# A change to a kernel

A Trainium2 kernel in Tile. Each change is traced through the code before it is run; then its result is given, and at the end why.

## The inputs

From the reference program:

~~~python
D_MODEL = 1024
BATCH = 1
SEQ = 1024
DEPTH = 1
HEAD_DIM = 64
N_Q_HEADS = 8
N_KV_HEADS = 2
Q_PER_KV = N_Q_HEADS // N_KV_HEADS
ATTN_WIDTH = N_Q_HEADS * HEAD_DIM
KV_WIDTH = N_KV_HEADS * HEAD_DIM
WINDOW = 128
BLOCK = 128
N_BUCKETS = 32
MAX_DISTANCE = 128
SSM_HEAD_DIM = 64
SSM_HEADS = 8
SSM_GROUPS = 2
HEADS_PER_GROUP = SSM_HEADS // SSM_GROUPS
SSM_WIDTH = SSM_HEADS * SSM_HEAD_DIM
D_STATE = 128
CONV_K = 4
CHUNK = 128
XBC_WIDTH = SSM_WIDTH + 2 * SSM_GROUPS * D_STATE
MIX_WIDTH = ATTN_WIDTH + SSM_WIDTH
IN_WIDTH = ATTN_WIDTH + 2 * KV_WIDTH + SSM_WIDTH + XBC_WIDTH + SSM_HEADS
D_FF = -(-8 * D_MODEL // (3 * 256)) * 256
EPS = 1e-6
kernel_name = "hymba_swa_sink_ssd_adaln_block"
_first_inputs = setup_inputs
_narrow_inputs = setup_inputs
~~~

The reference program's inputs, by name, type and shape:

~~~text
x: float32 [1, 1024, 1024]
c: float32 [1, 1024]
ada_w: float32 [1, 1024, 6144]
ada_b: float32 [1, 6144]
norm1: float32 [1, 1024]
w_in: float32 [1, 1024, 2312]
conv_w: float32 [1, 4, 1024]
conv_b: float32 [1, 1024]
dt_bias: float32 [1, 8]
A_log: float32 [1, 8]
D_skip: float32 [1, 8]
sinks: float32 [1, 8]
attn_out_norm: float32 [1, 512]
ssm_out_norm: float32 [1, 512]
w_o: float32 [1, 1024, 1024]
norm2: float32 [1, 1024]
w_gate_up: float32 [1, 1024, 5632]
w_down: float32 [1, 2816, 1024]
rel_bias: float32 [32, 8]
final_norm: float32 [1024]
~~~

## The kernel

This version passes the check below. Lines that stand in the diff are not repeated here, as marked.

~~~python
from contextlib import ExitStack
import concourse.bass as bass
import concourse.tile as tile
from concourse import mybir
from concourse._compat import with_exitstack
F32 = mybir.dt.float32
F32R = mybir.dt.float32r
AF = mybir.ActivationFunctionType
ALU = mybir.AluOpType
AX = mybir.AxisListType
PSUM = bass.MemoryType.PSUM
DRAM = bass.MemoryType.DRAM
P = 128
D = 1024
KT = 8
NF = 22
# ... lines 17 to 27 stand in the diff
    nc = tc.nc
    PS = ctx.enter_context(tc.tile_pool(name="ps", bufs=4, space=PSUM))
    DR = ctx.enter_context(tc.tile_pool(name="dr", bufs=1, space=DRAM))
    p_main = ctx.enter_context(tc.tile_pool(name="p_main", bufs=1))
    FR = p_main.tile([P, FR_N], F32R, name="FR")
    FP = p_main.tile([P, FP_N], F32, name="FP")
    def view(t, kb, shape):
        o, n = int(kb * 256), 1
        for d in shape:
            n *= d
        v = t[:, o:o + n]
        if len(shape) == 2:
            v = v.rearrange("p (a b) -> p a b", a=shape[0])
        elif len(shape) == 3:
            v = v.rearrange("p (a b c) -> p a b c", a=shape[0], b=shape[1])
        return v
    class Ring:
        def __init__(self, slots):
            self.slots, self.i = slots, 0
        def __call__(self, shape):
            t, kb = self.slots[self.i % len(self.slots)]
            self.i += 1
            return view(t, kb, shape)
    def ring_at(t, kb, size, n):
        return Ring([(t, kb + size * i) for i in range(n)])
    def dma(out, in_):
        tc.keep_in_program_order(nc.sync.dma_start(out, in_))
    def mm_bank(name):
        return PS.tile([P, 512], F32, tag="mm", bufs=4, name=name)
    def sm_bank(name):
        return PS.tile([P, 512], F32, tag="sm", bufs=4, name=name)
    def sub(out, a, b):
        nc.vector.tensor_tensor(out=out, in0=a, in1=b, op=ALU.subtract)
    def mul(out, a, b):
        nc.vector.tensor_tensor(out=out, in0=a, in1=b, op=ALU.mult)
    def add(out, a, b):
        nc.vector.tensor_tensor(out=out, in0=a, in1=b, op=ALU.add)
    def split(h, l, raw):
        nc.scalar.copy(h, raw)
        sub(l, raw, h.bitcast(F32))
    def mm3(ps, lh, ll, rh, rl, first, last):
        nc.tensor.matmul(ps, lhsT=lh, rhs=rh, start=first, stop=False)
        nc.tensor.matmul(ps, lhsT=lh, rhs=rl, start=False, stop=False)
        nc.tensor.matmul(ps, lhsT=ll, rhs=rh, start=False, stop=last)
    off = [0]
    def M(n):
        off[0] += n
        assert off[0] <= FP_MISC
        return FP[:, off[0] - n:off[0]]
    rings = {}
    def ring(shape, tag, bufs):
        n = 1
        for d in shape:
            n *= d
        if tag not in rings:
            rings[tag] = [[M(n) for _ in range(bufs)], 0]
        r = rings[tag]
        r[1] += 1
        ap = r[0][(r[1] - 1) % bufs]
        return ap if len(shape) == 1 else ap.rearrange("p (a b) -> p a b", a=shape[0])
    p_f1 = ExitStack()
    FA = p_f1.enter_context(tc.tile_pool(name="p_f1a", bufs=1)).tile([P, FA_N], F32, name="FA")
    p_w = tc.tile_pool(name="p_w", bufs=1)
    WV = p_w.__enter__().tile([P, 4 * 1296], F32R, name="WV")
    raw_ring = ring_at(FP, FP_MISC / 256, 4, 3)
    ws_ring = ring_at(FR, 80, 8, 3)
# ... lines 94 to 109 stand in the diff
    def rstd_of(ss, n, name, count):
        r = ring([count], f"rstd{count}", 4)
        nc.vector.tensor_scalar(out=r, in0=ss, scalar1=1.0 / n, scalar2=EPS, op0=ALU.mult, op1=ALU.add)
        nc.gpsimd.tensor_tensor(out=r, in0=r, in1=mhalf[:, 0:count], op=ALU.pow)
        return r
    def load_norm_x(t):
        xt = xa_t[t]
        dma(xt, x[t * P:(t + 1) * P, :])
        return xt
    def norm_rows(xt, name):
        ss = ring([1], "ss1", 4)
        nc.scalar.activation(sq_full, xt, AF.Square, accum_out=ss)
        r = rstd_of(ss, D, "r_" + name, 1)
        nc.vector.tensor_scalar(out=xt, in0=xt, scalar1=r, scalar2=None, op0=ALU.mult)
    xa = [load_norm_x(t) for t in range(4)]
    ps = sm_bank("ps_prm")
    nc.tensor.transpose(ps[:, 0:120], prm_r, ident[0:120, 0:120])
    pt = M(120)
    nc.vector.tensor_copy(pt, ps[:, 0:120])
    cond = M(8)
    th8 = M(8)
    nc.scalar.activation(th8, pt[:, C_C:C_C + 8], AF.Tanh, scale=0.5)
    nc.vector.scalar_tensor_tensor(out=cond, in0=th8, scalar=1.0, in1=pt[:, C_C:C_C + 8], op0=ALU.add, op1=ALU.mult)
    nc.vector.tensor_scalar(out=cond, in0=cond, scalar1=0.5, scalar2=None, op0=ALU.mult)
    nc.vector.tensor_scalar(out=bcb[:, 16:24], in0=bcb[:, 16:24], scalar1=0.5, scalar2=None, op0=ALU.mult)
# ... lines 135 to 143 stand in the diff
    g1 = M(8)
    def gemv_cols(accs, sh, g, kt, norm_col, sec, banks):
        ps = banks(f"ps_gv{sec}_{kt}")
        nc.tensor.matmul(ps[:, 0:1], lhsT=accs[0], rhs=ones[:, 0:1], start=True, stop=True)
        nc.tensor.matmul(ps[:, 1:2], lhsT=accs[1], rhs=ones[:, 0:1], start=True, stop=True)
        cb = C_ADAB + 8 * sec + kt
        add(sh[:, kt:kt + 1], ps[:, 0:1], pt[:, cb:cb + 1])
        nc.vector.scalar_tensor_tensor(out=g[:, kt:kt + 1], in0=ps[:, 1:2], scalar=1.0, in1=pt[:, cb + 8:cb + 9], op0=ALU.add, op1=ALU.add)
        mul(g[:, kt:kt + 1], g[:, kt:kt + 1], pt[:, norm_col + kt:norm_col + kt + 1])
    def h_tile(h, xts, kt, sh, g, name, banks):
        ps = banks("ps_" + name)
        for i in range(4):
# ... lines 156 to 162 stand in the diff
        n = 1
        for d in shape:
            n *= d
        raw = raw_ring(shape)
        hl = ws_ring([2, n])
        h, l = hl[:, 0], hl[:, 1]
        if len(shape) == 2:
            h, l = (v.rearrange("p (a b) -> p a b", a=shape[0]) for v in (h, l))
        return raw, h, l
    def load_w(src, shape):
        raw, h, l = wtiles(shape)
        dma(raw, src)
        split(h, l, raw)
        return h, l
    acc5 = [sm_bank(f"qk0_{f}") for f in range(4)] + [mm_bank("qk0_4")]
    hts = [[], []]
# ... lines 179 to 192 stand in the diff
        for f in range(5):
            mm3(acc5[f], wh[:, f * P:(f + 1) * P], wl[:, f * P:(f + 1) * P], h[:, 0], h[:, 1], kt == 0, kt == KT - 1)
    qk = [view(FA, 56.25, [5, 512]), view(FA, 0, [5, 512])]
    for f in range(5):
        nc.scalar.copy(qk[0][:, f], acc5[f])
    xb = [load_norm_x(t) for t in range(4, 8)]
    for t in range(4):
        norm_rows(xb[t], f"xb{t}")
    for kt in range(KT):
        hts[1].append(h_tile(view(FR, 32 + 4 * kt, [2, 512]), xb, kt, sh1, g1, f"h1_{kt}", mm_bank))
    wv = []
    for kt in range(KT):
        raw = raw_ring([648])
        dma(raw, w_vz[kt])
        w2 = view(WV, 1296 / 256 * (kt - 4), [2, 648]) if kt >= 4 else view(FR, 64 + 5.0625 * kt if kt < 3 else 104, [2, 648])
        h, l = w2[:, 0], w2[:, 1]
        split(h, l, raw)
        wv.append((h, l))
    v_sb = [view(FA, 10 + 0.5 * t, [P]) for t in range(8)]
    gz_ring = ring_at(FA, 32, 2, 2)
    gz_d = [DR.tile([P, 512], F32, tag=f"gzd{t}", name=f"gzd{t}") for t in range(8)]
    dtr = M(64).rearrange("p (a b) -> p a b", a=8)
    def vz_tile(t):
        hb, o = hts[t // 4], (t % 4) * P
        pa, pb = mm_bank(f"vza{t}"), mm_bank(f"vzb{t}")
        for half, ps in ((0, pa), (1, pb)):
            c = slice(324 * half, 324 * half + 324)
            for kt in range(KT):
                hh, hl = hb[kt][:, 0, o:o + P], hb[kt][:, 1, o:o + P]
                mm3(ps[:, 0:324], hh, hl, wv[kt][0][:, c], wv[kt][1][:, c], kt == 0, kt == KT - 1)
        nc.scalar.copy(v_sb[t], pa[:, 0:P])
        gz = gz_ring([512])
        for ps, a, b, o2 in ((pa, 128, 324, 0), (pb, 0, 316, 196)):
            n = b - a
            th = th_ring([512])
            nc.scalar.activation(th[:, 0:n], ps[:, a:b], AF.Tanh, scale=0.5)
# ... lines 229 to 239 stand in the diff
        split(h, l, raw)
        ps = mm_bank(f"psqk1_{f}")
        fm_tile(1, h, l, ps)
        nc.scalar.copy(qk[1][:, f], ps)
    oh = view(FA, 44, [384])[0:32]
    nc.scalar.dma_start(oh, cst[0:32, K_OH:K_OH + 384])
    mk = view(FA, 45.5, [384])[0:8]
    nc.scalar.dma_start(mk, cst[0:8, K_MASK:K_MASK + 384])
    relt = M(8)[0:32]
# ... lines 249 to 256 stand in the diff
    nc.scalar.dma_start(gr, bass.AP(gd.tensor, gd.offset, [[0, P], [1, 3072]]))
    tb = view(FA, 36, [8, 256])
    nc.scalar.dma_start(tb, bass.AP(gr.tensor, gr.offset + 127, [[3071, P], [384, 8], [1, 256]]))
    p_w.__exit__(None, None, None)
# ... lines 261 to 267 stand in the diff
        for k in range(4):
            nc.tensor.transpose(ps[:, k * P:(k + 1) * P], yn[:, k * P:(k + 1) * P], ident)
        pv = ps.rearrange("p (k t) -> p k t", k=4)
        nc.scalar.copy(m[:, 0, :, o:o + P], pv)
        sub(m[:, 1, :, o:o + P], pv, m[:, 0, :, o:o + P].bitcast(F32))
    def attn(t):
        q, o = qk[t // 4], (t % 4) * P
        nk = 1 if t == 0 else 2
# ... lines 276 to 281 stand in the diff
            rows = slice(64 * g, 64 * g + 64)
            ks = [(q, 512 // 4 * (t % 4 - nk + 1), W)] if t % 4 >= nk - 1 else [(qk[t // 4 - 1], 384, P), (q, 0, P)]
            for u in range(2):
                c = 256 * u
                for src, k0, n in ks:
# ... lines 287 to 300 stand in the diff
        add(ds, ds, es)
        nc.vector.reciprocal(out=ds, in_=ds)
        pT = view(FB, 8, [8, 2, P])
        per = 4 // nk
        for j in range(0, 8, per):
            ps = sm_bank(f"pst{t}_{j}")
            for a in range(per):
                for b in range(nk):
                    c = (a * nk + b) * P
                    nc.tensor.transpose(ps[:, c:c + P], sc[:, j + a, ko + b * P:ko + (b + 1) * P], ident)
            nc.scalar.copy(pT[:, j:j + per, 0:nk], ps.rearrange("p (a b q) -> p a b q", a=per, b=nk))
        py = sm_bank(f"psy{t}")
        for h in range(8):
            g = h // 4
            for b in range(nk):
                tk = t - nk + 1 + b
                nc.tensor.matmul(py[:, h * 64:(h + 1) * 64], lhsT=pT[:, h, b], rhs=v_sb[tk][:, 64 * g:64 * g + 64], start=(b == 0), stop=(b == nk - 1))
# ... lines 318 to 326 stand in the diff
    xraw_ring = ring_at(FA, 52, 2.125, 2)
    xbc_sb = [[view(FA, 16 + 2 * f, [512]) for f in range(8)],
              [view(FA, 56.25 + 2 * f if f < 5 else 26 + 2 * f, [512]) for f in range(8)]]
    def xbc_tile(half, f):
        h, l = load_w(w_xbc[f], [KT, P])
        ps = mm_bank(f"psx{half}_{f}")
        fm_tile(half, h, l, ps)
        rw = xraw_ring([515])
        nc.vector.tensor_copy(rw[:, 0:3], halo[:, f])
        nc.scalar.copy(rw[:, 3:515], ps)
        if half == 0:
            nc.vector.tensor_copy(halo[:, f], rw[:, 512:515])
        y = xbc_sb[half][f]
        cw = lambda k: pt[:, C_CW + 8 * k + f:C_CW + 8 * k + f + 1]
        nc.vector.tensor_scalar(out=y, in0=rw[:, 0:512], scalar1=cw(0), scalar2=pt[:, C_CB + f:C_CB + f + 1], op0=ALU.mult, op1=ALU.add)
        for k in range(1, 4):
            nc.vector.scalar_tensor_tensor(out=y, in0=rw[:, k:k + 512], scalar=cw(k), in1=y, op0=ALU.mult, op1=ALU.add)
        th = th_ring([512])
        nc.scalar.activation(th, y, AF.Tanh, scale=0.5)
        nc.vector.scalar_tensor_tensor(out=y, in0=th, scalar=1.0, in1=y, op0=ALU.add, op1=ALU.mult)
    state = view(FA, 50, [512])
    def ssd_prep(half):
        x_ = dtr[:, 4 * half:4 * half + 4].rearrange("p a b -> p (a b)")
        w = ring([6, 32], "spw", 1)
        e, u, d, iz, ln, dt = (w[:, i] for i in range(6))
        nc.vector.scalar_tensor_tensor(out=e, in0=x_, scalar=-1.0, in1=x_, op0=ALU.mult, op1=ALU.max)
        nc.scalar.activation(e, e, AF.Exp, scale=-1.0)
        nc.vector.tensor_scalar(out=u, in0=e, scalar1=1.0, scalar2=None, op0=ALU.add)
        nc.scalar.activation(ln, u, AF.Ln)
        nc.vector.tensor_scalar(out=d, in0=u, scalar1=-1.0, scalar2=None, op0=ALU.add)
        nc.vector.tensor_scalar(out=iz, in0=d, scalar1=0.0, scalar2=None, op0=ALU.is_equal)
        add(ln, ln, iz)
        add(d, d, iz)
        nc.vector.reciprocal(out=d, in_=d)
        mul(ln, ln, d)
        mul(ln, ln, e)
        nc.vector.scalar_tensor_tensor(out=dt, in0=x_, scalar=0.0, in1=ln, op0=ALU.max, op1=ALU.add)
        s = ring([3, 32], "ssd_s", 2)
        dta, dth, dtd = s[:, 0], s[:, 1], s[:, 2]
        mul(dta.rearrange("p (a b) -> p a b", b=8), dt.rearrange("p (a b) -> p a b", b=8), aneg.unsqueeze(1).to_broadcast([P, 4, 8]))
        nc.vector.tensor_scalar(out=dth, in0=dt, scalar1=0.5, scalar2=None, op0=ALU.mult)
        ps = sm_bank(f"psc{half}")
        for i, m in enumerate((tri, ones, strict)):
            nc.tensor.matmul(ps[:, 32 * i:32 * i + 32], lhsT=m, rhs=dta, start=True, stop=True)
        ex = ring([3, 32], "ssd_e", 2)
# ... lines 372 to 405 stand in the diff
        mul(e4, e4, cb.unsqueeze(2).to_broadcast([P, 2, 4, P]))
        ps = sm_bank(f"xst{t}")
        for f in range(4):
            nc.tensor.transpose(ps[:, f * P:(f + 1) * P], xb_[f][:, o:o + P], ident)
        xs = view(FB, 6, [3, 512])
# ... lines 411 to 417 stand in the diff
            for g in range(2):
                nc.tensor.matmul(ps[:, 256 * g:256 * g + 256], lhsT=xb_[6 + g][:, o:o + P], rhs=state[:, 256 * g:256 * g + 256], start=True, stop=True)
            mul(hd(y), hd(ps), bch(ex[:, 0, hs]))
            add(y, y, xs[:, 0])
        ps = sm_bank(f"ydg{t}")
        for h in range(8):
            nc.tensor.matmul(ps[:, 64 * h:64 * h + 64], lhsT=E[:, h], rhs=xs[:, 1, 64 * h:64 * h + 64], start=True, stop=True)
        add(y, ps, y if t > 0 else xs[:, 0])
        gz = gz_ring([512])
        nc.scalar.dma_start(gz, gz_d[t])
        mul(y, y, gz)
        if t < 7:
            ps = sm_bank(f"st{t}")
            for g in range(2):
                nc.tensor.matmul(ps[:, 256 * g:256 * g + 256], lhsT=bt[:, g], rhs=xs[:, 2, 256 * g:256 * g + 256], start=True, stop=True)
# ... lines 433 to 465 stand in the diff
        xbc_tile(0, f)
    for t in range(4, 8):
        attn(t)
    prep = ssd_prep(0)
    for t in range(4):
# ... lines 471 to 487 stand in the diff
    hf_ring = ring_at(FA, 66.25, 2, 2)
    sq_full = view(FB, 12, [D])
    def out_proj(half):
        xr = []
        for t in range(4):
            r = view(FA, 16 + 4 * t, [D])
            dma(r, x[(4 * half + t) * P:(4 * half + t + 1) * P, :])
            xr.append(r)
        for e in range(2):
            banks = [mm_bank(f"wo{half}{e}{t}") for t in range(4)]
            for u in range(4):
                raw, h, l = wtiles([2, 512])
                dma(raw, w_o[e, u])
                for j in range(2):
                    nw = pt[:, C_AON + 2 * u + j:C_AON + 2 * u + j + 1]
                    nc.scalar.activation(h[:, j], raw[:, j], AF.Copy, scale=nw)
                    nc.vector.scalar_tensor_tensor(out=l[:, j], in0=raw[:, j], scalar=nw, in1=h[:, j].bitcast(F32), op0=ALU.mult, op1=ALU.subtract)
                for t in range(4):
                    m = mix[half][u // 2]
                    for j in range(2):
                        k = (2 * u + j) % 4
                        mm3(banks[t], m[:, 0, k, t * P:(t + 1) * P], m[:, 1, k, t * P:(t + 1) * P], h[:, j], l[:, j], u == 0 and j == 0, u == 3 and j == 1)
# ... lines 510 to 516 stand in the diff
        xn = []
        for t in range(4):
            ss = ring([1], "ss1", 4)
            nc.scalar.activation(sq_full, xr[t], AF.Square, accum_out=ss)
            r = rstd_of(ss, D, f"r2_{half}{t}", 1)
            n = xr[t]
            nc.vector.tensor_scalar(out=n, in0=xr[t], scalar1=r, scalar2=None, op0=ALU.mult)
            xn.append(n)
        for kt in range(KT):
            h_tile(h2[half][kt], xn, kt, sh2, g2, f"h2{half}_{kt}", sm_bank)
    act = {}
    def gate_up(f, half):
        pss = []
        for s in range(2):
            if half == 0 or f not in resident:
                h, l = load_w(w_gu[f + NF * s], [KT, P])
                resident[(f, s)] = (h, l)
            h, l = resident[(f, s)]
            ps = mm_bank(f"psgu{f}{s}{half}")
            for kt in range(KT):
                t = h2[half][kt]
                mm3(ps, h[:, kt], l[:, kt], t[:, 0], t[:, 1], kt == 0, kt == KT - 1)
            pss.append(ps)
        ah = act_slot(f, half)
        act[f, half] = ah
        sg = rb["sg"]([512])
        nc.scalar.activation(sg, pss[0], AF.Silu)
        mul(sg, sg, pss[1])
        nc.scalar.copy(ah[:, 0], sg)
        sub(ah[:, 1], sg, ah[:, 0].bitcast(F32))
    resident = {}
    wdn = {}
    rb = {"sg": ring_at(FB, 16, 2, 2)}
# ... lines 550 to 560 stand in the diff
        ps = mm_bank(name)
        for i, f in enumerate(fs):
            w = wdn[f, e]
            a, o = act[f, t // 4], (t % 4) * P
            mm3(ps, a[:, 0, o:o + P], a[:, 1, o:o + P], w[:, 0], w[:, 1], i == 0, i == len(fs) - 1)
        return ps
    out_proj(0)
# ... lines 568 to 581 stand in the diff
        gate_up(f, 1)
    gate2 = None
    for b, fs in enumerate(FBLOCKS):
        if b > 0:
            for f in fs:
                resident[f] = True
                gate_up(f, 0)
# ... lines 589 to 595 stand in the diff
            for e in range(2):
                load_dn(fs, e)
                for t in range(8):
                    ps = down_tile(fs, t, e, f"dn{b}{e}{t}")
                    es = slice(512 * e, 512 * e + 512)
                    if b == 0:
                        nc.scalar.copy(yacc[t][:, es], ps)
# ... lines 603 to 621 stand in the diff
                r = rstd_of(s1, D, f"rf{t}", 1)
                nc.vector.scalar_tensor_tensor(out=yacc[t], in0=yacc[t], scalar=r, in1=fnb, op0=ALU.mult, op1=ALU.mult)
                dma(out[t * P:(t + 1) * P, :], yacc[t])
def _constants():
    import numpy as np
    k = np.zeros((P, K_N), np.float32)
# ... lines 628 to 636 stand in the diff
    bucket = np.where(n < 16, n, np.minimum(large, 31)).astype(np.int32)
    ok = (dist >= 0) & (dist < 128)
    k[0:32, K_OH:K_OH + 384] = (np.arange(32)[:, None] == bucket[None, :]) & ok[None, :]
    k[0:8, K_MASK:K_MASK + 384] = np.where(ok, 0.0, NEG)[None, :]
    return k
def _layout(inputs):
    import numpy as np
    a = {k: np.asarray(v) for k, v in inputs.items()}
    o = {}
    o["x"] = a["x"].reshape(1024, D)
    ada = a["ada_w"][0].reshape(8, P, 6, 8, P)
    o["ada01"] = ada[:, :, 0:2].transpose(3, 1, 2, 0, 4)
    o["ada_rest"] = a["ada_w"][0].reshape(8, P, 6, D)[:, :, 2:].transpose(2, 0, 1, 3)
    w = a["w_in"][0]
    q = w[:, 0:512].reshape(D, 2, 4, 64).transpose(0, 2, 1, 3).reshape(D, 512)
    o["w_qk"] = np.concatenate([q, w[:, 512:640]], 1).reshape(8, P, 640)
    o["w_vz"] = np.concatenate([w[:, 640:1280], w[:, 2304:2312]], 1).reshape(8, P, 648)
    o["w_xbc"] = w[:, 1280:2304].reshape(8, P, 8, P).transpose(2, 1, 0, 3)
    o["w_o"] = a["w_o"][0].reshape(4, 2, P, 2, 512).transpose(3, 0, 2, 1, 4)
    o["w_gu"] = a["w_gate_up"][0].reshape(8, P, 44, P).transpose(2, 1, 0, 3)
    o["w_dn"] = a["w_down"][0]
    o["prm"] = np.concatenate([a[k].reshape(-1, P) for k in
                               ("c", "ada_b", "norm1", "norm2", "attn_out_norm", "ssm_out_norm", "conv_w", "conv_b")], 0)
    o["bc"] = np.concatenate([a[k].reshape(-1) for k in ("dt_bias", "A_log", "D_skip", "sinks")])
    o["rel"] = a["rel_bias"]
    o["adab_g"] = a["ada_b"].reshape(6, D)[[2, 5]]
    o["fnorm"] = a["final_norm"]
    o["cst"] = _constants()
    return {k: np.ascontiguousarray(v) for k, v in o.items()}
def kernel(**inputs):
    import concourse.bacc as bacc
    from concourse.bass_utils import run_bass_kernel_spmd
    arrays = _layout(inputs)
    nc = bacc.Bacc("TRN2", target_bir_lowering=False, num_devices=1, dynamic_dma_scratch_size=1024)
    args = [nc.dram_tensor(f"in_{k}", v.shape, mybir.dt.from_np(v.dtype), kind="ExternalInput").ap() for k, v in arrays.items()]
    args.append(nc.dram_tensor("out", (1024, D), F32, kind="ExternalOutput").ap())
    with tile.TileContext(nc) as tc:
        hymba_layer(tc, *args)
    r = run_bass_kernel_spmd(nc, [{f"in_{k}": v for k, v in arrays.items()}], core_ids=[0])
    return r.results[0]["out"].reshape(1, 1024, D)
~~~

## The check

Each version is built for the chip and then run in the instruction-level simulator with its race detector on. The run must end, and the outputs must be finite and agree with the reference within bounds. A version can fail by a data race, a semaphore race, a deadlock, NaN or inf, wrong values, a read of memory that it has not written, or a refusal by the build. The simulator fills memory that was never written with NaN and refuses most reads of bytes that still belong to an earlier tile. Tile gives a tile its slot at its first write; tiles of one tag take their slots in the order in which the code first writes them, while other ready work may be reordered; a deadlock over slots is found when the kernel is built.

## Change 1, to the kernel above

~~~diff
--- before.py
+++ after.py
@@ -17,11 +17,11 @@
 EPS = 1e-6
 NEG = -1e30
 C_C, C_ADAB, C_N1, C_N2, C_AON, C_SON, C_CW, C_CB = 0, 8, 56, 64, 72, 76, 80, 112
-K_ID, K_TRI, K_TRIQ, K_STR, K_ONE, K_OH, K_MASK = 0, 128, 256, 384, 512, 640, 1024
-K_N = 1408
-FP_MISC = 1792
-FR_N, FP_N, FA_N, FB_N, GR_N, GF_N = 113 * 256, FP_MISC + 3072, 70 * 256 + 64, 5184, 8192, 58 * 256
-FBLOCKS = [list(range(a, b)) for a, b in ((0, 4), (4, 8), (8, 12), (12, 16), (16, 20), (20, 22))]
+K_ID, K_TRI, K_STR, K_ONE, K_SEL, K_OH, K_MASK = 0, 128, 256, 384, 512, 524, 908
+K_N = 1292
+FP_MISC = 1728
+FR_N, FP_N, FA_N, FB_N, GR_N, GF_N = 113 * 256 + 128, FP_MISC + 3072, 70 * 256 + 64, 5184, 10240, 50 * 256
+FBLOCKS = [list(range(a, b)) for a, b in ((0, 4), (4, 6), (6, 10), (10, 14), (14, 18), (18, 22))]
 @with_exitstack
 def hymba_layer(ctx: ExitStack, tc: tile.TileContext, x, ada01, ada_rest, w_qk, w_vz, w_xbc,
                 w_o, w_gu, w_dn, prm, bc, rel, adab_g, fnorm, cst, out):
@@ -94,16 +94,16 @@
     xa_t = [view(FA, 4 * t, [D]) for t in range(8)]
     ada_ring = ring_at(FA, 32, 8, 2)
     hf_ring = ring_at(FA, 48, 2, 2)
-    gacc_ring = ring_at(FA, 52, 0.5, 4)
+    gacc_ring = ring_at(FA, 52, 1, 2)
     th_ring = ring_at(FA, 66.25, 2, 2)
     sq_full = view(FA, 66.25, [D])
     kc = M(K_OH)
-    prm_r = M(P)[0:120]
+    prm_r = view(FA, 52, [P])[0:120]
     nc.scalar.dma_start(prm_r, prm)
     nc.scalar.dma_start(kc, cst[:, 0:K_OH])
     bcb = M(32)
     nc.scalar.dma_start(bcb, bc.partition_broadcast(P))
-    ident, tri, triq = kc[:, K_ID:K_ID + P], kc[:, K_TRI:K_TRI + P], kc[:, K_TRIQ:K_TRIQ + P]
+    ident, tri = kc[:, K_ID:K_ID + P], kc[:, K_TRI:K_TRI + P]
     strict, ones = kc[:, K_STR:K_STR + P], kc[:, K_ONE:K_ONE + P]
     mhalf = M(8)
     nc.vector.memset(mhalf, -0.5)
@@ -135,9 +135,12 @@
     aneg = M(8)
     nc.scalar.activation(aneg, bcb[:, 8:16], AF.Exp)
     nc.vector.tensor_scalar(out=aneg, in0=aneg, scalar1=-1.0, scalar2=None, op0=ALU.mult)
+    aneg4 = M(32).rearrange("p (r h) -> p r h", r=4)
+    for r in range(4):
+        nc.vector.tensor_scalar(out=aneg4[:, r], in0=aneg, scalar1=1.0 if r < 2 else -1.0, scalar2=None, op0=ALU.mult)
+    sel = [kc[:, K_SEL + j:K_SEL + j + 1] for j in range(4)]
+    delta = kc[:, K_SEL + 4:K_SEL + 12]
     dtb, dskip, sinkb = bcb[:, 0:8], bcb[:, 16:24], bcb[:, 24:32]
-    strr = view(FR, 112, [P])
-    nc.vector.tensor_copy(strr, strict)
     for t in range(4):
         norm_rows(xa[t], f"xa{t}")
     sh1 = M(8)
@@ -156,7 +159,7 @@
             nc.tensor.transpose(ps[:, i * P:(i + 1) * P], xts[i][:, kt * P:(kt + 1) * P], ident)
         hf = hf_ring([512])
         nc.scalar.activation(hf, ps, AF.Identity, scale=g[:, kt:kt + 1], bias=sh[:, kt:kt + 1])
-        nc.vector.tensor_copy(h[:, 0], hf)
+        nc.scalar.copy(h[:, 0], hf)
         sub(h[:, 1], hf, h[:, 0].bitcast(F32))
         return h
     def wtiles(shape):
@@ -179,14 +182,11 @@
     for kt in range(KT):
         blk = ada_ring([2, 8, P])
         dma(blk, ada01[kt])
-        accs = []
-        for s in range(2):
-            a = gacc_ring([P])
-            nc.vector.tensor_scalar(out=a, in0=blk[:, s, 0], scalar1=cond[:, 0:1], scalar2=None, op0=ALU.mult)
-            for kk in range(1, 8):
-                nc.vector.scalar_tensor_tensor(out=a, in0=blk[:, s, kk], scalar=cond[:, kk:kk + 1], in1=a, op0=ALU.mult, op1=ALU.add)
-            accs.append(a)
-        gemv_cols(accs, sh1, g1, kt, C_N1, 0, mm_bank)
+        a = gacc_ring([2, P])
+        nc.vector.tensor_scalar(out=a, in0=blk[:, :, 0], scalar1=cond[:, 0:1], scalar2=None, op0=ALU.mult)
+        for kk in range(1, 8):
+            nc.vector.scalar_tensor_tensor(out=a, in0=blk[:, :, kk], scalar=cond[:, kk:kk + 1], in1=a, op0=ALU.mult, op1=ALU.add)
+        gemv_cols((a[:, 0], a[:, 1]), sh1, g1, kt, C_N1, 0, mm_bank)
         wh, wl = load_w(w_qk[kt], [640])
         h = h_tile(view(FR, 4 * kt, [2, 512]), xa, kt, sh1, g1, f"h0_{kt}", mm_bank)
         hts[0].append(h)
@@ -229,11 +229,38 @@
             nc.vector.scalar_tensor_tensor(out=gz[:, o2:o2 + n], in0=th[:, 0:n], scalar=1.0, in1=ps[:, a:b], op0=ALU.add, op1=ALU.mult)
         add(dtr[:, t], pb[:, 316:324], dtb)
         nc.scalar.dma_start(gz_d[t], gz)
-    for t in range(8):
-        vz_tile(t)
     def fm_tile(half, h, l, bank, kts=range(KT)):
         for kt in kts:
             mm3(bank, h[:, kt], l[:, kt], hts[half][kt][:, 0], hts[half][kt][:, 1], kt == 0, kt == KT - 1)
+    for t in range(4):
+        vz_tile(t)
+    def ada_row(sec, a):
+        for kk in range(8):
+            raw = raw_ring([D])
+            dma(raw, ada_rest[sec - 2, kk])
+            if kk == 0:
+                nc.vector.tensor_scalar(out=a, in0=raw, scalar1=cond[:, 0:1], scalar2=None, op0=ALU.mult)
+            else:
+                nc.vector.scalar_tensor_tensor(out=a, in0=raw, scalar=cond[:, kk:kk + 1], in1=a, op0=ALU.mult, op1=ALU.add)
+        return a
+    def gate(sec, g, a):
+        ada_row(sec, a)
+        row = raw_ring([D])[0:1]
+        dma(row, adab_g[(sec - 2) // 3:(sec - 2) // 3 + 1])
+        add(a[0:1], a[0:1], row)
+        for e in range(2):
+            ps = sm_bank(f"psg{sec}_{e}")
+            nc.tensor.matmul(ps, lhsT=ones, rhs=a[:, 512 * e:512 * e + 512], start=True, stop=True)
+            nc.scalar.copy(g[e], ps)
+    arow = [view(FA, 0, [D]), view(FA, 4, [D])]
+    gate1 = [view(FA, 14, [512]), view(FA, 48, [512])]
+    gate(2, gate1, arow[0])
+    sh2, g2 = M(8), M(8)
+    a3, a4 = ada_row(3, arow[1]), ada_row(4, arow[0])
+    for kt in range(KT):
+        gemv_cols((a3[:, kt * P:(kt + 1) * P], a4[:, kt * P:(kt + 1) * P]), sh2, g2, kt, C_N2, 3, sm_bank)
+    for t in range(4, 8):
+        vz_tile(t)
     for f in range(5):
         raw, h, l = wtiles([KT, P])
         dma(raw, w_qk.rearrange("k p f -> p k f")[:, :, f * P:(f + 1) * P])
@@ -249,8 +276,8 @@
     nc.scalar.dma_start(relt, rel)
     ps = sm_bank("ps_rel")
     nc.tensor.matmul(ps[0:8, 0:384], lhsT=relt, rhs=oh, start=True, stop=True)
-    grow = view(FA, 14, [384])[0:8]
-    add(grow, ps[0:8, 0:384], mk)
+    grow = view(FA, 52, [384])[0:8]
+    nc.vector.scalar_tensor_tensor(out=grow, in0=ps[0:8, 0:384], scalar=8.0, in1=mk, op0=ALU.mult, op1=ALU.add)
     gd = DR.tile([8, 384], F32, tag="gd", name="gd")
     nc.scalar.dma_start(gd, grow)
     gr = DR.tile([P, 3072], F32, tag="gr", name="gr")
@@ -261,7 +288,6 @@
     FB = p_f1.enter_context(tc.tile_pool(name="p_f1b", bufs=1)).tile([P, FB_N], F32, name="FB")
     mix = [[view(FR, 64, [2, 4, 512]), view(FR, 0, [2, 4, 512])], [view(FR, 16, [2, 4, 512]), view(FR, 32, [2, 4, 512])]]
     y_ring = ring_at(FA, 44, 2, 2)
-    sq_half = view(FA, 48, [512])
     def mix_out(yn, t, part, name):
         m, o = mix[t // 4][part], (t % 4) * P
         ps = sm_bank("psm_" + name)
@@ -276,6 +302,8 @@
         ko = P if t == 0 else 0
         W = nk * P
         sc = view(FB, 0, [8, 256])
+        st = ring([4, 8], "ast", 2)
+        negm, ds, es, mx = (st[:, j] for j in range(4))
         for j in range(4):
             ps = sm_bank(f"pss{t}_{j}")
             g = j % 2
@@ -287,14 +315,11 @@
                     nc.tensor.matmul(ps[:, c:c + n], lhsT=q[rows, 2 * (j // 2) + u, o:o + P], rhs=src[rows, 4, k0:k0 + n], start=True, stop=True)
                     c += n
             h0 = 4 * g + 2 * (j // 2)
-            pv = ps.rearrange("p (g k) -> p g k", g=2)[:, :, 0:W]
-            nc.vector.scalar_tensor_tensor(out=sc[:, h0:h0 + 2, ko:256], in0=pv, scalar=0.125, in1=tb[:, h0:h0 + 2, ko:256], op0=ALU.mult, op1=ALU.add)
-        st = ring([3, 8], "ast", 2)
-        negm, ds, es = st[:, 0], st[:, 1], st[:, 2]
-        nc.vector.tensor_reduce(out=negm, in_=sc[:, :, ko:256], axis=AX.X, op=ALU.max)
-        nc.vector.tensor_tensor(out=negm, in0=negm, in1=sinkb, op=ALU.max)
-        sub(es, sinkb, negm)
-        nc.vector.tensor_scalar(out=negm, in0=negm, scalar1=-1.0, scalar2=None, op0=ALU.mult)
+            for h in (h0, h0 + 1):
+                nc.vector.tensor_tensor_reduce(out=sc[:, h, ko:256], in0=ps[:, 256 * (h - h0):256 * (h - h0) + W], in1=tb[:, h, ko:256], scale=0.125,
+                                               scalar=sinkb[:, h:h + 1], op0=ALU.add, op1=ALU.max, accum_out=mx[:, h:h + 1])
+        sub(es, sinkb, mx)
+        nc.vector.tensor_scalar(out=negm, in0=mx, scalar1=-1.0, scalar2=None, op0=ALU.mult)
         nc.scalar.activation(es, es, AF.Exp)
         for h in range(8):
             nc.scalar.activation(sc[:, h, ko:256], sc[:, h, ko:256], AF.Exp, bias=negm[:, h:h + 1], accum_out=ds[:, h:h + 1])
@@ -318,9 +343,9 @@
         y = y_ring([512])
         mul(y.rearrange("p (h d) -> p h d", h=8), py.rearrange("p (h d) -> p h d", h=8), ds.unsqueeze(2).to_broadcast([P, 8, 64]))
         ss = ring([1], "ss1", 4)
-        nc.scalar.activation(sq_half, y, AF.Square, accum_out=ss)
+        nc.scalar.activation(view(FB, 14, [512]), y, AF.Square, accum_out=ss)
         r = rstd_of(ss, 512, f"ra{t}", 1)
-        nc.vector.tensor_scalar(out=y, in0=y, scalar1=r, scalar2=None, op0=ALU.mult)
+        nc.scalar.activation(y, y, AF.Copy, scale=r)
         mix_out(y, t, 0, f"a{t}")
     halo = M(24).rearrange("p (a b) -> p a b", a=8)
     nc.vector.memset(halo, 0.0)
@@ -372,34 +397,45 @@
         nc.scalar.activation(ex.rearrange("p a b -> p (a b)"), ps[:, 0:96], AF.Exp)
         nc.vector.tensor_scalar(out=ex[:, 0], in0=ex[:, 0], scalar1=0.5, scalar2=None, op0=ALU.mult)
         mul(dtd, dth, ex[:, 2])
-        hl = view(FR, 112.5 + 0.25 * half, [2, 32])
-        nc.vector.tensor_copy(hl[:, 0], dta)
-        sub(hl[:, 1], dta, hl[:, 0].bitcast(F32))
-        return s, ex, hl
+        dta4 = view(FB, 16, [4, 32])
+        mul(dta4.rearrange("p c (r h) -> p c r h", r=4), dt.rearrange("p (c h) -> p c h", h=8).unsqueeze(2).to_broadcast([P, 4, 4, 8]),
+            aneg4.unsqueeze(1).to_broadcast([P, 4, 4, 8]))
+        ps = sm_bank(f"pacs{half}")
+        nc.tensor.matmul(ps[:, 0:P], lhsT=dta4.rearrange("p c q -> p (c q)"), rhs=tri, start=True, stop=True)
+        zh = view(FR, 112, [P])
+        nc.scalar.copy(zh, ps[:, 0:P])
+        z = view(FB, 16.5, [P])
+        nc.vector.tensor_scalar(out=z, in0=ps[:, 0:P], scalar1=sel[1], scalar2=None, op0=ALU.mult)
+        nc.vector.scalar_tensor_tensor(out=z, in0=zh.bitcast(F32), scalar=sel[0], in1=z, op0=ALU.mult, op1=ALU.add)
+        vt = view(FR, 112.5 + 0.5 * half, [P])
+        nc.vector.tensor_scalar(out=vt, in0=z, scalar1=sel[3], scalar2=sel[2], op0=ALU.mult, op1=ALU.add)
+        nc.vector.tensor_scalar(out=z, in0=z, scalar1=sel[2], scalar2=sel[3], op0=ALU.mult, op1=ALU.add)
+        w2 = view(FR, 104 + 4 * half, [8, P])
+        mul(w2, z.unsqueeze(1).to_broadcast([P, 8, P]), delta.unsqueeze(2).to_broadcast([P, 8, P]))
+        return s, ex, vt, w2
     def hd(ap):
         return ap.rearrange("p (h d) -> p h d", h=8)
     def bch(ap):
         return ap.unsqueeze(2).to_broadcast([P, 8, 64])
     def ssd_chunk(t, prep):
-        s, ex, hl = prep
+        s, ex, vt, w2 = prep
         half, o = t // 4, (t % 4) * P
         xb_, hs = xbc_sb[half], slice(8 * (t % 4), 8 * (t % 4) + 8)
-        R = view(FR, 104, [2, 8, P])
-        for i in range(2):
-            mul(R[:, i], tri.unsqueeze(1).to_broadcast([P, 8, P]), hl[:, i, hs].bitcast(F32).unsqueeze(2).to_broadcast([P, 8, P]))
+        rows = slice(32 * (t % 4), 32 * (t % 4) + 32)
         E = view(FB, 0, [8, P])
         for j in range(2):
             ps = sm_bank(f"seg{t}_{j}")
-            for i in range(2):
-                nc.tensor.matmul(ps, lhsT=strr, rhs=R[:, i, 4 * j:4 * j + 4].rearrange("p h l -> p (h l)"), start=(i == 0), stop=(i == 1))
-            nc.scalar.activation(E[:, 4 * j:4 * j + 4].rearrange("p h l -> p (h l)"), ps, AF.Exp)
+            nc.tensor.matmul(ps, lhsT=vt[rows], rhs=w2[rows, 4 * j:4 * j + 4].rearrange("p h l -> p (h l)"), start=True, stop=True)
+            e = E[:, 4 * j:4 * j + 4].rearrange("p h l -> p (h l)")
+            nc.scalar.activation(e, ps, AF.Relu, scale=-1.0)
+            nc.scalar.activation(e, e, AF.Exp, scale=-1.0)
         ps = sm_bank(f"cb{t}")
         for g in range(2):
             nc.tensor.matmul(ps[:, g * P:(g + 1) * P], lhsT=xb_[4 + g][:, o:o + P], rhs=xb_[6 + g][:, o:o + P], start=True, stop=True)
         for g in range(2):
             nc.tensor.transpose(ps[:, 256 + g * P:256 + (g + 1) * P], xb_[4 + g][:, o:o + P], ident)
         cb = view(FB, 4, [2, P])
-        mul(cb, ps[:, 0:256].rearrange("p (g l) -> p g l", g=2), triq.unsqueeze(1).to_broadcast([P, 2, P]))
+        nc.vector.scalar_tensor_tensor(out=cb, in0=ps[:, 0:256].rearrange("p (g l) -> p g l", g=2), scalar=0.25, in1=tri.unsqueeze(1).to_broadcast([P, 2, P]), op0=ALU.mult, op1=ALU.mult)
         bt = view(FB, 5, [2, P])
         nc.scalar.activation(bt.rearrange("p g n -> p (g n)"), ps[:, 256:512], AF.Copy, scale=0.5)
         e4 = E.rearrange("p (g h) l -> p g h l", g=2)
@@ -411,7 +447,7 @@
         nc.scalar.copy(xs[:, 0], ps)
         mul(hd(xs[:, 1]), hd(xs[:, 0]), bch(s[:, 1, hs]))
         mul(hd(xs[:, 2]), hd(xs[:, 0]), bch(s[:, 2, hs]))
-        mul(hd(xs[:, 0]), hd(xs[:, 0]), bch(dskip))
+        nc.gpsimd.tensor_tensor(out=hd(xs[:, 0]), in0=hd(xs[:, 0]), in1=bch(dskip), op=ALU.mult)
         y = y_ring([512])
         if t > 0:
             ps = sm_bank(f"yoff{t}")
@@ -433,33 +469,15 @@
             if t == 0:
                 nc.scalar.copy(state, ps)
             else:
-                mul(hd(state), hd(state), bch(ex[:, 1, hs]))
+                nc.gpsimd.tensor_tensor(out=hd(state), in0=hd(state), in1=bch(ex[:, 1, hs]), op=ALU.mult)
                 add(state, state, ps)
         ss = ring([2], "ss2", 4)
         for g in range(2):
-            nc.scalar.activation(sq_half[:, 0:256], y[:, 256 * g:256 * g + 256], AF.Square, accum_out=ss[:, g:g + 1])
+            nc.scalar.activation(view(FB, 12, [256]), y[:, 256 * g:256 * g + 256], AF.Square, accum_out=ss[:, g:g + 1])
         r = rstd_of(ss, 4 * 256, f"rs{t}", 2)
         for g in range(2):
             nc.vector.tensor_scalar(out=y[:, 256 * g:256 * g + 256], in0=y[:, 256 * g:256 * g + 256], scalar1=r[:, g:g + 1], scalar2=0.5, op0=ALU.mult, op1=ALU.mult)
         mix_out(y, t, 1, f"s{t}")
-    def ada_row(sec, a):
-        for kk in range(8):
-            raw = raw_ring([D])
-            dma(raw, ada_rest[sec - 2, kk])
-            if kk == 0:
-                nc.vector.tensor_scalar(out=a, in0=raw, scalar1=cond[:, 0:1], scalar2=None, op0=ALU.mult)
-            else:
-                nc.vector.scalar_tensor_tensor(out=a, in0=raw, scalar=cond[:, kk:kk + 1], in1=a, op0=ALU.mult, op1=ALU.add)
-        return a
-    def gate(sec, g, a):
-        ada_row(sec, a)
-        row = raw_ring([D])[0:1]
-        dma(row, adab_g[(sec - 2) // 3:(sec - 2) // 3 + 1])
-        add(a[0:1], a[0:1], row)
-        for e in range(2):
-            ps = sm_bank(f"psg{sec}_{e}")
-            nc.tensor.matmul(ps, lhsT=ones, rhs=a[:, 512 * e:512 * e + 512], start=True, stop=True)
-            nc.scalar.copy(g[:, 512 * e:512 * e + 512], ps)
     for t in range(4):
         attn(t)
     for f in range(8):
@@ -471,17 +489,9 @@
         ssd_chunk(t, prep)
     for f in range(8):
         xbc_tile(1, f)
-    arow = [view(FA, 0, [D]), view(FA, 4, [D])]
-    gate1 = view(FA, 10, [D])
-    gate(2, gate1, arow[0])
     prep = ssd_prep(1)
     for t in range(4, 8):
         ssd_chunk(t, prep)
-    sh2 = M(8)
-    g2 = M(8)
-    a3, a4 = ada_row(3, arow[1]), ada_row(4, arow[0])
-    for kt in range(KT):
-        gemv_cols((a3[:, kt * P:(kt + 1) * P], a4[:, kt * P:(kt + 1) * P]), sh2, g2, kt, C_N2, 3, sm_bank)
     x1_d = [DR.tile([P, D], F32, tag=f"x1d{t}", name=f"x1d{t}") for t in range(8)]
     h2 = [[view(FR, 64 + 4 * k if k < 4 else 4 * k - 16, [2, 512]) for k in range(8)], [view(FR, 16 + 4 * k, [2, 512]) for k in range(8)]]
     wot_ring = ring_at(FA, 52, 2.125, 2)
@@ -510,7 +520,7 @@
             for t in range(4):
                 es = slice(512 * e, 512 * e + 512)
                 tmp = wot_ring([512])
-                mul(tmp, banks[t], gate1[:, es])
+                mul(tmp, banks[t], gate1[e])
                 add(xr[t][:, es], xr[t][:, es], tmp)
         for t in range(4):
             dma(x1_d[4 * half + t], xr[t])
@@ -550,11 +560,13 @@
     def act_slot(f, half):
         i = f % 4
         return view(FR, 48 + 4 * i, [2, 512]) if half == 0 else view(GR, 4 * i, [2, 512])
-    def load_dn(fs, e):
+    def load_dn(fs, e, scaled=False):
         for f in fs:
             raw = rb["rawd"]([512])
             dma(raw, w_dn[f * P:(f + 1) * P, 512 * e:512 * e + 512])
             w = rb["wd"]([2, 512])
+            if scaled:
+                mul(raw, raw, gate2[:, 512 * e:512 * e + 512])
             split(w[:, 0], w[:, 1], raw)
             wdn[f, e] = w
     def down_tile(fs, t, e, name):
@@ -568,14 +580,15 @@
     for f in FBLOCKS[0]:
         gate_up(f, 0)
     out_proj(1)
+    print("misc used", off[0])
     p_f1.close()
     p_g = ctx.enter_context(tc.tile_pool(name="p_g", bufs=1))
     GR = p_g.tile([P, GR_N], F32R, name="GR")
     GF = p_g.tile([P, GF_N], F32, name="GF")
     rb["sg"] = ring_at(GF, 38, 2, 2)
     rb["rawd"] = ring_at(GF, 32, 2, 3)
-    rb["wd"] = Ring([(FR, 104), (FR, 108)] + [(GR, 16 + 4 * i) for i in range(4)])
-    x1_ring = ring_at(GF, 50, 4, 2)
+    rb["wd"] = Ring([(FR, 104), (FR, 108)] + [(GR, 16 + 4 * i) for i in range(6)])
+    x1_ring = raw_ring
     yacc = [view(GF, 4 * t, [D]) for t in range(8)]
     resident = {}
     for f in FBLOCKS[0]:
@@ -589,7 +602,7 @@
                 gate_up(f, 1)
         if b == len(FBLOCKS) - 2:
             gate2 = view(GF, 42, [D])
-            gate(5, gate2, view(GF, 50, [D]))
+            gate(5, [gate2[:, 0:512], gate2[:, 512:1024]], view(GF, 46, [D]))
             fnb = view(GF, 46, [D])
             dma(fnb, fnorm.partition_broadcast(P))
         if b < len(FBLOCKS) - 1:
@@ -603,19 +616,20 @@
                     else:
                         add(yacc[t][:, es], yacc[t][:, es], ps)
         else:
-            load_dn(fs, 0)
-            load_dn(fs, 1)
+            for t in range(8):
+                x1 = x1_ring([D])
+                dma(x1, x1_d[t])
+                mul(yacc[t], yacc[t], gate2)
+                add(yacc[t], yacc[t], x1)
+            load_dn(fs, 0, True)
+            load_dn(fs, 1, True)
             for t in range(8):
                 ss = ring([2], "ss2", 4)
-                x1 = x1_ring([D])
-                dma(x1, x1_d[t])
                 for e in range(2):
                     ps = down_tile(fs, t, e, f"dn{b}{e}{t}")
                     es = slice(512 * e, 512 * e + 512)
                     ya = yacc[t][:, es]
                     add(ya, ya, ps)
-                    mul(ya, ya, gate2[:, es])
-                    add(ya, ya, x1[:, es])
                     nc.scalar.activation(rb["sg"]([512]), ya, AF.Square, accum_out=ss[:, e:e + 1])
                 s1 = ring([1], "ss1", 4)
                 add(s1, ss[:, 0:1], ss[:, 1:2])
@@ -628,9 +642,14 @@
     i = np.arange(P)
     k[:, K_ID:K_ID + P] = np.eye(P)
     k[:, K_TRI:K_TRI + P] = i[:, None] <= i[None, :]
-    k[:, K_TRIQ:K_TRIQ + P] = 0.25 * (i[:, None] <= i[None, :])
     k[:, K_STR:K_STR + P] = i[:, None] > i[None, :]
     k[:, K_ONE:K_ONE + P] = 1.0
+    r = (i // 8) % 4
+    k[:, K_SEL] = np.where(r % 2 == 0, 1.0, -1.0)
+    k[:, K_SEL + 1] = r % 2
+    k[:, K_SEL + 2] = r < 2
+    k[:, K_SEL + 3] = r >= 2
+    k[:, K_SEL + 4:K_SEL + 12] = (i % 8)[:, None] == np.arange(8)[None, :]
     dist = 255 - np.arange(384)
     n = np.maximum(dist, 0)
     large = 16 + (np.log(np.maximum(n, 1) / 16) / np.log(128 / 16) * 16).astype(np.int32)
~~~

### Trace

1. Hunks in order.
 - Header: kc loses K_TRIQ and gains 12 selector columns; FP_MISC 1792→1728, FR +128 floats, GR 40 KiB, GF 50 KiB; FBLOCKS regrouped.
 - Setup: prm_r at FA 52; gacc ring 1 KiB × 2; aneg4, sel, delta; strr removed.
 - h_tile: the hi copy moves to ScalarE. The qk loop builds both sections in one accumulator.
 - ada_row, gate and the sh2/g2 work move between vz tiles 3 and 4; gate1 becomes two halves at FA 14 and FA 48.
 - Bias: grow at FA 52, scaled by 8. attn: `tensor_tensor_reduce`, scratch at FB 14, ScalarE scaling.
 - ssd_prep/ssd_chunk: the segment sum becomes a K=32 product; cb by stt; two multiplies go to GpSimd; scratch at FB 12.
 - Tail: wd ring of 8, x1 through raw_ring, gate2 folded into w_dn. A `print`. New constants.

2. Space, in bytes. First phase: FR 113.5 KiB = 116224; FP 4800 floats = 19200; FA 17984 floats = 71936; WV or FB 5184 floats = 20736. The sum is 228096 (222.75 KiB), against 227840 before. Active SBUF is 224 KiB = 229376; `dynamic_dma_scratch_size=1024` leaves 228352 if that is the whole reservation, so 256 bytes remain. Last phase: 116224 + 19200 + 40960 + 51200 = 227584, smaller. It fits on that reading, with little margin.

3. Does misc fit 1728? Visible uses are kc 524, bcb 32, mhalf 8, pt 120, cond and th8 16, aneg 8, aneg4 32, sh1/g1 16, dtr 64, relt 8, sh2/g2 16, halo 24: 868. Rings: rstd 4+8, ss 4+8, ast 64, spw 192, ssd_s 192, ssd_e 192: 664. The total is 1532. The old visible total was 1728 under 1792, so unseen uses are at most 64, and 1596 passes the assert.

4. prm_r at FA 52 [128] covers 52–52.5, inside the first gacc slot. Its readers finish with the transpose into ps_prm, which precedes the first gacc write in the code; Tile tracks the overlap. `blk[:, :, kk]` is [P,2,128], matching `a`; `a[:, 0]` and `a[:, 1]` are the shift and scale sections, as accs[0] and accs[1] were.

5. Who else lives at FA 0–8, 14–16 and 48–50 when the gates run? xa (0–16) was last read by the half-0 h_tile; hf_ring (48–52) was last read by h1. v_sb is 10–14. arow[0] is reused for a4 after the gate matmuls read it, again a tracked overlap. qk[1] (0–10) is written only by the later `nc.scalar.copy(qk[1][:, f], ps)`. Afterwards gate1 must survive to out_proj(1): oh 44–45.5, mk 45.5–47, y_ring 44–48, state 50–52, xraw 52–56.25, xbc[0] 16–32, xbc[1] 56.25–66.25 and 36–42, xr 16–32, wot 52–56.25. None touches 14–16 or 48–50; grow left 14 and sq_half left 48.
 cond, raw_ring and adab_g exist by then. acc5's sm banks are copied out before the gates ask for sm slots, so no slot cycle shows. Each raw_ring DMA waits for the earlier readers of its slot.

6. Attention. grow = 8·rel + mask, so tb holds eight times the bias. If the fused op gives (in0 + in1)·scale, the score is 0.125·qk + rel, as before; masked entries become −1.25e29, which exp sends to 0. The other reading, in0·scale + in1, would give 8·rel and wrong values. The Trainium skill does not say which holds; the 8 and the 0.125 agree only with the first.
 For t=0, W=128 and ko=128: in0 is 128 wide, in1 `tb[:, h, 128:256]`. For t=5, W=256. `scalar=sinkb[:, h:h + 1]` starts the maximum at the sink, so mx replaces the old reduce and max. Only in0 is PSUM, which the Trainium skill's PSUM page allows: one tensor input of a VectorE instruction. FB 14–16 lies in pT (8–16), and its write comes after py; tracked.

7. Does the segment product have the right sign and layout? Partition q = 32c + 8r + h. `dta4` holds dt·aneg with sign + for r<2 and − for r≥2. Multiplying by tri gives A[q,l], the inclusive cumulative sum, or −A.
 sel0 is +1 for even r and −1 for odd; sel1 is r odd. Even rows: z = zh. Odd rows: z = ps − zh. So r = 0..3 hold hi A, lo A, hi −A, lo −A.
 vt = z·sel3 + sel2: ones for r<2, −A for r≥2. Then z becomes A for r<2 and ones for r≥2; delta keeps head q%8. vt is taken before z is overwritten, in code order. For chunk 0, rows 0–31: out[s,h,l] = A[l] − A[s]. Chunk 2 uses rows 64–95 and chunk 3 rows 96–127, with c = 2 and 3.
 For l ≥ s the value is ≤ 0, so Relu(−x) = |x| and Exp(−|x|) is right. For l < s it is exp(0) = 1, then zeroed by tri in cb. No overflow.

8. Precision: hi and lo are both kept, so the F32R product loses only a rounding of lo. Subtracting cumulative sums costs about fp32 rounding of A, more than before but small.

9. Operand rules of those matmuls. Both operands are F32R tiles written as F32R, 32 rows starting at the same partition. The Trainium skill's TensorE page lists row starts 0/32/64/96, so chunk 3 at 96 is legal on that account; a narrower builder check cannot be excluded from the lines. Does a bank see two row tiles? Each seg bank takes one matmul of one row tile, and is reused only after ScalarE has read it.

10. Memory: zh FR 112–112.5, vt 112.5–113 and 113–113.5, w2 104–108 and 108–112. FR ends at 113.5. ws_ring is 80–104; wv[3] at 104–109 is dead after vz 7. dta4 FB 16–16.5 and z 16.5–17 are clear of E, cb, bt, xs and pT. All are written before being read.

11. GpSimd multiplies touch xs, dskip, state and ex, all SBUF. xs[:,1] and xs[:,2] are read before the in-place xs[:,0]; Tile orders the engines. FB 12–13 is scratch.

12. Tail. act_slot for f = 6..9 gives 2,3,0,1 and for 18..21 the same: distinct. The last block needs 4 × 2 = 8 wd slots; the ring has 2 + 6, ending at GR 40. GF: yacc 0–32, rawd 32–38, sg 38–42, gate2 42–46, fnb and the gate's accumulator 46–50, overlapping in sequence.
 Algebra: (Σ earlier)·gate2 + x1 + a·(w·gate2) equals the old form. gate2 is equal on all partitions because of `lhsT=ones`, so scaling w rows is valid. gate2 is ready at b = 4, the scaling at b = 5. x1 in raw_ring gets 4 KiB slots.

13. Leftover names: triq, strr, the hl of ssd_prep and ssd_chunk, and sq_half show no remaining printed use.

14. No fault was found. The riskiest new access is `vt[rows]` with `w2[rows, ...]` at partitions 96–127, closed by the 0/32/64/96 starts; next are the scale order of the fused reduce, consistent with `scalar=8.0`, and the narrow SBUF margin. The forecast is a pass, with a build refusal the likeliest alternative.

Verdict before the run: it passes the check (chance of passing: 76 in 100).

### Result

The version passed the check.

## Why change 1 passed

A near version produced NaN or inf:

~~~text
NonfiniteError: dt.float32@seg0_0_2288_set:[[512, 128], [1, 512]]_acted has 27117 nonfinite elements, 41.37725830078125%
~~~

From that version to this one:

~~~diff
--- before.py
+++ after.py
@@ -427,5 +427,7 @@
             ps = sm_bank(f"seg{t}_{j}")
             nc.tensor.matmul(ps, lhsT=vt[rows], rhs=w2[rows, 4 * j:4 * j + 4].rearrange("p h l -> p (h l)"), start=True, stop=True)
-            nc.scalar.activation(E[:, 4 * j:4 * j + 4].rearrange("p h l -> p (h l)"), ps, AF.Exp)
+            e = E[:, 4 * j:4 * j + 4].rearrange("p h l -> p (h l)")
+            nc.scalar.activation(e, ps, AF.Relu, scale=-1.0)
+            nc.scalar.activation(e, e, AF.Exp, scale=-1.0)
         ps = sm_bank(f"cb{t}")
         for g in range(2):
@@ -437,7 +439,6 @@
         bt = view(FB, 5, [2, P])
         nc.scalar.activation(bt.rearrange("p g n -> p (g n)"), ps[:, 256:512], AF.Copy, scale=0.5)
-        for g in range(2):
-            e = E[:, 4 * g:4 * g + 4]
-            nc.vector.scalar_tensor_tensor(out=e, in0=e, scalar=1.0, in1=cb[:, g].unsqueeze(1).to_broadcast([P, 4, P]), op0=ALU.min, op1=ALU.mult)
+        e4 = E.rearrange("p (g h) l -> p g h l", g=2)
+        mul(e4, e4, cb.unsqueeze(2).to_broadcast([P, 2, 4, P]))
         ps = sm_bank(f"xst{t}")
         for f in range(4):
~~~

The easiest place to break is the exponential of the new segment product. The old code multiplied `strr` by `R`, which held `tri` times the hi/lo pair, so for l < s no k satisfies both k > s and k <= l and the exponent was 0. The new product of `vt[rows]` and `w2[rows, ...]` forms A[l] - A[s] for every pair. A is a running sum of non-positive terms, so for l < s the difference is positive and can be large.

`nc.scalar.activation(e, ps, AF.Relu, scale=-1.0)` turns each such entry into 0, and `AF.Exp` with `scale=-1.0` then gives 1. For l >= s the usual decay results. `cb`, built with `tri`, zeroes the l < s entries afterwards.

The near version applied `AF.Exp` straight to `ps` and clamped later with `op0=ALU.min`. Its message names the activated `seg0_0` bank: 27117 of 128 × 512 = 65536 entries. Four heads have 4 × 8128 = 32512 entries with l < s, so the count fits that triangle. The activation's result was reported before the clamp could matter. The deciding rule comes from the message: a non-finite activation result fails the check. Whether the later `min` would have given finite outputs on a chip is not run.

The trace in hindsight. Step 7 decided it: "For l < s it is exp(0) = 1, then zeroed by tri in cb. No overflow." One slip is found, without effect on the result: step 11 says "xs[:,1] and xs[:,2] are read before the in-place xs[:,0]", but the two `mul` lines before it write `xs[:, 1]` and `xs[:, 2]`, reading `xs[:, 0]`. The pass settles three open doubts for this check: the order in `tensor_tensor_reduce` (step 6), the build's acceptance of row start 96 (step 9), and whether the SBUF margin of step 2 suffices. Step 2's reading of the scratch reservation was a guess.

To carry over. When a masked prefix sum is replaced by a difference of cumulative sums, check the sign of the exponent on the entries masked later, and that a bound is applied before the exponential rather than after it.
